# Transformer block with pooling, local attention, product-key experts and final norm

A Trainium2 kernel in Tile, and a series of changes to it. Each change is traced through the code, then its result is given.

The front part computes adaLN modulation rows, a normalised and transposed input, window pooling, local attention with context keys and an output projection, with the projections' fp32 operands split into high and low parts for three-term matmuls. The routing part finds the top 16 keys per half and head on the Vector engine, decodes them to expert indices and gates, and writes dense gate weights for 384 tokens to `w_dram`. The main loop runs 128 expert blocks for those tokens into six PSUM accumulators, while the other 128 tokens are served by 256 indirect gathers through the `gr` tag. Tiles share slots by tag, and Tile orders readers and writers from their accesses; from `tc.manual_schedule()` on, the code sets the instruction order. The end applies the gate row `g2row`, the residual and the final norm.

## The inputs

The reference program's inputs, by name, type and shape:

~~~text
x: float32 [1, 512, 1024]
c: float32 [1, 1024]
ctx: float32 [1, 256, 1024]
c_ctx: float32 [1024]
ada_w: float32 [1, 1024, 6144]
ada_b: float32 [1, 6144]
norm1_g: float32 [1, 1024]
w_in: float32 [1, 1024, 2048]
pool_w: float32 [1, 4, 128, 128]
pool_scale: float32 [1, 512]
na_rpb: float32 [1, 8, 15, 31]
w_out: float32 [1, 1024, 1024]
norm2_g: float32 [1, 1024]
peer_wq: float32 [1, 1024, 2048]
peer_keys: float32 [1, 8, 2, 128, 128]
peer_u: float32 [1, 16384, 1024]
peer_v: float32 [1, 16384, 1024]
final_g: float32 [1024]
~~~

## The kernel

This version passes the check below.

~~~python
from contextlib import ExitStack
import concourse.bass as bass
import concourse.tile as tile
from concourse import mybir
F32 = mybir.dt.float32
F32R = mybir.dt.float32r
BF = mybir.dt.bfloat16
F16 = mybir.dt.float16
I32 = mybir.dt.int32
U32 = mybir.dt.uint32
AF = mybir.ActivationFunctionType
OP = mybir.AluOpType
AX = mybir.AxisListType
P = 128
D = 1024
KC = D // P
SEQ = 512
CTX = 256
H = 8
NK = 128
TOPK = 16
EPS = 1e-6
NEG = -1e30
TD = 384
NAHEAD = 48
AH0 = 28
TW = 32
NTB = TD // TW
TB = 16
GSCALE = 32768.0
WCH = 4
SIZES = [16 // (a + 1) for a in range(16)]
STARTS = [sum(SIZES[:a]) for a in range(16)]
NCAND = sum(SIZES)
WINDOWS = (2, 4, 8, 16)
def build(tc, A, out, taps=None):
    nc = tc.nc
    es = ExitStack()
    with es:
        _build(tc, nc, es, A, out, taps or {})
def _build(tc, nc, es, A, out, taps):
    PS = bass.MemoryType.PSUM
    persist = es.enter_context(tc.tile_pool(name="persist", bufs=1))
    stream = es.enter_context(tc.tile_pool(name="stream", bufs=1))
    dram = es.enter_context(tc.tile_pool(name="dram", bufs=1, space=bass.MemoryType.DRAM))
    ps1 = es.enter_context(tc.tile_pool(name="ps1", bufs=2, space=PS))
    def tap(name, ap):
        if name in taps:
            nc.sync.dma_start(taps[name], ap)
    act = nc.scalar.activation
    def mm3(o, lh, ll, rh, rl, start, stop):
        nc.tensor.matmul(o, lh, rh, start=start, stop=False)
        nc.tensor.matmul(o, lh, rl, start=False, stop=False)
        nc.tensor.matmul(o, ll, rh, start=False, stop=stop)
    def split(x, hi, lo):
        act(hi, x, AF.Copy)
        nc.vector.tensor_sub(lo, x, hi.bitcast(F32))
    dma_engines = [nc.sync]
    def load_raw(src, eng=None):
        t = stream.tile([P, KC, 256], F32, tag="raw", name="raw", bufs=3)
        (eng or nc.sync).dma_start(t, src)
        return t
    def load_split(src):
        t = load_raw(src)
        hi = stream.tile([P, KC, 256], F32R, tag="whi", name="whi", bufs=2)
        lo = stream.tile([P, KC, 256], F32R, tag="wlo", name="wlo", bufs=2)
        split(t, hi, lo)
        return hi, lo
    identf = persist.tile([P, P], F32, name="identf")
    nc.sync.dma_start(identf, A["ident"])
    small = persist.tile([P, 68], F32, name="small")
    nc.sync.dma_start(small, A["small"])
    g1T, g2T, psc, adab = small[:, 0:8], small[:, 8:16], small[:, 16:20], small[:, 20:68]
    edge = persist.tile([P, 64], F32, name="edge")
    nc.sync.dma_start(edge, A["edge"])
    mhalf = persist.tile([P, 8], F32, name="mhalf")
    nc.vector.memset(mhalf, -0.5)
    xq = [persist.tile([P, D], F32, name=f"xq{t}") for t in range(4)]
    modT = persist.tile([P, 48, 2], F32, name="modT")
    front = ExitStack()
    fp = front.enter_context(tc.tile_pool(name="front", bufs=1))
    psf = front.enter_context(tc.tile_pool(name="psf", bufs=2, space=PS))
    ccr = fp.tile([P, 16], F32, name="ccr")
    nc.sync.dma_start(ccr, A["cc"])
    cc = persist.tile([P, KC, 2], F32, name="cc")
    ccf = cc.rearrange("p k c -> p (k c)")
    et = fp.tile([P, 16], F32, name="et")
    act(et, ccr, AF.Exp, scale=-1.0)
    nc.vector.tensor_scalar_add(et, et, 1.0)
    nc.vector.reciprocal(et, et)
    nc.vector.tensor_mul(ccf, ccr, et)
    ones = persist.tile([P, P], F32, name="ones")
    nc.vector.memset(ones, 1.0)
    def load_ada(c, kp):
        t = stream.tile([P, 2, D], F32, tag="raw", name="awr", bufs=3)
        nc.sync.dma_start(t, A["ada"][c, kp])
        return t
    def ada_pe(c):
        pts = [ps1.tile([P, 512], F32, tag="p1", name="pada") for _ in range(2)]
        for kp in range(4):
            w = load_ada(c, kp)
            for j in range(2):
                k = 2 * kp + j
                for n in range(2):
                    nc.tensor.matmul(pts[n][0:2, :], cc[:, k, :], w[:, j, n * 512:(n + 1) * 512],
                                     start=k == 0, stop=k == KC - 1)
        rows = [fp.tile([2, 512], F32, tag="pr", name="arow", bufs=3) for _ in range(2)]
        for n in range(2):
            act(rows[n], pts[n][0:2, :], AF.Copy)
        pt = psf.tile([P, 512], F32, tag="O", name="pada2")
        for k in range(KC):
            nc.tensor.transpose(pt[:, 2 * k:2 * k + 2], rows[k // 4][:, (k % 4) * P:(k % 4 + 1) * P], identf[0:2, 0:2])
        nc.vector.tensor_add(modT[:, 8 * c:8 * c + 8, :], pt[:, 0:16].rearrange("p (a c) -> p a c", c=2),
                             adab[:, 8 * c:8 * c + 8][:, :, None].to_broadcast([P, 8, 2]))
    def ada_dve(c, pool, tag, bufs):
        acc = pool.tile([P, D], F32, tag=tag, name="aacc", bufs=bufs)
        for kp in range(4):
            w = load_ada(c, kp)
            for j in range(2):
                k = 2 * kp + j
                if k == 0:
                    nc.vector.tensor_scalar(acc, w[:, j, :], cc[:, k, 0:1], None, op0=OP.mult)
                else:
                    nc.vector.scalar_tensor_tensor(acc, w[:, j, :], cc[:, k, 0:1], acc, op0=OP.mult, op1=OP.add)
        return acc
    def ada_col(c, acc):
        pt = ps1.tile([P, 512], F32, tag="p1", name="pcol")
        for k in range(KC):
            nc.tensor.matmul(pt[:, k:k + 1], acc[:, k * P:(k + 1) * P], ones[:, 0:1], start=True, stop=True)
        nc.vector.tensor_add(modT[:, 8 * c:8 * c + 8, 0], pt[:, 0:8], adab[:, 8 * c:8 * c + 8])
    def ada_row(c, acc, row, pool):
        for n in range(2):
            b = pool.tile([1, 512], F32, tag="pr" if pool is fp else "cand", name="brow", bufs=3 if pool is fp else 1)
            hs = slice(n * 512, (n + 1) * 512)
            nc.scalar.dma_start(b, A["ada_b"][c:c + 1, hs])
            nc.vector.tensor_add(acc[0:1, hs], acc[0:1, hs], b)
            pt = ps1.tile([P, 512], F32, tag="p1", name="prow")
            nc.tensor.matmul(pt, ones, acc[:, n * 512:(n + 1) * 512], start=True, stop=True)
            act(row[:, n * 512:(n + 1) * 512], pt, AF.Copy)
    ada_pe(0)
    ada_pe(1)
    for t in range(4):
        nc.scalar.dma_start(xq[t], A["x"][t * P:(t + 1) * P, :])
    cxt = []
    for t in range(2):
        c_ = fp.tile([P, D], F32, tag="cx", name="cx", bufs=2)
        nc.scalar.dma_start(c_, A["ctx"][t * P:(t + 1) * P, :])
        cxt.append(c_)
    am1 = fp.tile([P, KC, 2], F32, name="am1")
    nc.vector.tensor_scalar_add(am1, modT[:, 8:16, :], 1.0)
    nc.vector.tensor_mul(am1, am1, g1T[:, :, None].to_broadcast([P, KC, 2]))
    def rstd_of(x, pool):
        st = pool.tile([P, 2], F32, tag="st", name="st", bufs=4)
        scr = pool.tile([P, D], BF, tag="pool", name="sq", bufs=3)
        act(scr, x, AF.Square, accum_out=st[:, 0:1])
        nc.vector.tensor_scalar(st[:, 1:2], st[:, 0:1], 1.0 / D, EPS, op0=OP.mult, op1=OP.add)
        nc.gpsimd.tensor_tensor(st[:, 0:1], st[:, 1:2], mhalf[:, 0:1], op=OP.pow)
        return st[:, 0:1]
    def norm_T(tiles, a_of, b_of, hi, lo, runs, pool, pst, keep=None):
        n = len(tiles)
        dg = pool.tile([P, 4, P], F32, tag="pr", name="dg", bufs=3)
        for t, x in enumerate(tiles):
            r = rstd_of(x, pool)
            nc.vector.tensor_scalar(dg[:, t, :], identf, r, None, op0=OP.mult)
        for k in range(KC):
            pt = pst.tile([P, 512], F32, tag="T", name="pT")
            for t in range(n):
                nc.tensor.matmul(pt[:, t * P:(t + 1) * P], tiles[t][:, k * P:(k + 1) * P], dg[:, t, :],
                                 start=True, stop=True)
            tmp = pool.tile([P, 512], F32, tag="pr", name="htmp", bufs=3)
            for dst, src in runs:
                act(dst(tmp), src(pt), AF.Identity, bias=b_of(k), scale=a_of(k))
            w = n * P
            nc.vector.tensor_copy(hi[:, k, :w], tmp[:, :w])
            nc.vector.tensor_sub(lo[:, k, :w], tmp[:, :w], hi[:, k, :w].bitcast(F32))
            if keep is not None:
                keep(k, tmp)
    chi = fp.tile([P, KC, CTX], F32R, tag="m8", name="chi", bufs=2)
    clo = fp.tile([P, KC, CTX], F32R, tag="m8", name="clo", bufs=2)
    norm_T(cxt, lambda k: am1[:, k, 1:2], lambda k: modT[:, k, 1:2], chi, clo,
           [(lambda t: t[:, :CTX], lambda p: p[:, :CTX])], fp, psf)
    hhi = persist.tile([P, KC, SEQ], F32R, tag="hhi", name="hhi")
    hlo = persist.tile([P, KC, SEQ], F32R, tag="hlo", name="hlo")
    def edges(t):
        return t.rearrange("p (a c) -> p a c", c=64)[:, ::7, :]
    norm_T(xq, lambda k: am1[:, k, 0:1], lambda k: modT[:, k, 0:1], hhi, hlo,
           [(lambda t: t[:, 64:448], lambda p: p[:, 0:384]),
            (edges, lambda p: p[:, 384:512].rearrange("p (a c) -> p a c", c=64))], fp, psf)
    VN = [fp.tile([P, 512], F32, name=f"vn{t}") for t in range(6)]
    KT = [fp.tile([P, SEQ + CTX], F32, name=f"kT{j}") for j in range(4)]
    QZ = [fp.tile([P, 2, SEQ], F32, name=f"qz{j}") for j in range(4)]
    for j in range(4):
        nc.vector.memset(QZ[j][64:128, 0, :], 0.0)
        nc.vector.memset(QZ[j][0:64, 1, :], 0.0)
    xps = []
    for g in (4, 5, 6, 7, 2, 3, 0, 1):
        whi, wlo = load_split(A["w_in"][g])
        sec, half = divmod(g, 2)
        if sec == 3:
            for t in range(6):
                pt = psf.tile([P, 512], F32, tag="S", name="pz")
                sh, sl = (hhi, hlo) if t < 4 else (chi, clo)
                c0 = (t if t < 4 else t - 4) * P
                for k in range(KC):
                    mm3(pt[:, :256], sh[:, k, c0:c0 + P], sl[:, k, c0:c0 + P], whi[:, k, :], wlo[:, k, :],
                        k == 0, k == KC - 1)
                act(VN[t][:, half * 256:half * 256 + 256], pt[:, :256], AF.Copy)
            continue
        for j in range(2):
            jj = half * 2 + j
            cs = slice(j * P, (j + 1) * P)
            pt = psf.tile([P, 512], F32, tag="S", name="pz")
            for k in range(KC):
                mm3(pt, whi[:, k, cs], wlo[:, k, cs], hhi[:, k, :], hlo[:, k, :], k == 0, k == KC - 1)
            if sec == 2:
                act(KT[jj][:, :SEQ], pt, AF.Copy)
                pc = psf.tile([P, 512], F32, tag="O", name="pz2")
                for k in range(KC):
                    mm3(pc[:, :CTX], whi[:, k, cs], wlo[:, k, cs], chi[:, k, :], clo[:, k, :], k == 0, k == KC - 1)
                act(KT[jj][:, SEQ:], pc[:, :CTX], AF.Copy)
            elif sec == 1:
                for e in range(2):
                    r = slice(e * 64, e * 64 + 64)
                    act(QZ[jj][r, e, 0:384], pt[r, 64:448], AF.Copy, scale=0.125)
                    act(QZ[jj][r, e, 384:512].rearrange("p (a c) -> p a c", c=64), edges(pt[r, :]), AF.Copy, scale=0.125)
            else:
                xp = fp.tile([P, 528], F32, tag="xp", name="xp", bufs=4)
                nc.vector.memset(xp[:, 0:8], 0.0)
                nc.vector.memset(xp[:, 520:528], 0.0)
                act(xp[:, 8:520].rearrange("p (r c) -> p r c", c=64), pt.rearrange("p (c r) -> p r c", r=8), AF.Copy)
                xps.append(xp)
    mixh = persist.tile([P, KC, SEQ], F32R, tag="hhi", name="mixh")
    mixl = persist.tile([P, KC, SEQ], F32R, tag="hlo", name="mixl")
    def pooling(g, x):
        w = WINDOWS[g]
        pw = fp.tile([P, P], F32, tag="pw", name="pw", bufs=2)
        nc.scalar.dma_start(pw, A["pool_w"][g])
        s = fp.tile([P, 528], F32, tag="pool", name="pl", bufs=3)
        nc.vector.tensor_add(s[:, 1:528], x[:, 0:527], x[:, 1:528])
        lo_, hi_ = 1, 528
        step = 1
        while step * 2 < w:
            s2 = fp.tile([P, 528], F32, tag="pool", name="pl", bufs=3)
            a, b = lo_ + step, hi_ - step
            nc.vector.tensor_add(s2[:, a:b], s[:, a - step:b - step], s[:, a + step:b + step])
            s, lo_, hi_, step = s2, a, b, step * 2
        hw = w // 2
        nc.vector.tensor_mul(s[:, 8:8 + hw], s[:, 8:8 + hw], edge[:, g * 16:g * 16 + hw])
        nc.vector.tensor_mul(s[:, 520 - hw:520], s[:, 520 - hw:520], edge[:, g * 16 + 8:g * 16 + 8 + hw])
        po = fp.tile([P, 512], F32, tag="pool", name="po", bufs=3)
        sv = s[:, 8:520].rearrange("p (r c) -> p c r", c=64)
        xv = x[:, 8:520].rearrange("p (r c) -> p c r", c=64)
        pv = po.rearrange("p (c r) -> p c r", r=8)
        for d0, s0, n in ((0, 8, 48), (48, 0, 8), (56, 56, 8)):
            nc.vector.scalar_tensor_tensor(pv[:, d0:d0 + n, :], sv[:, s0:s0 + n, :], 1.0 / w, xv[:, s0:s0 + n, :],
                                           op0=OP.mult, op1=OP.subtract)
        pt = ps1.tile([P, 512], F32, tag="p1", name="pp")
        nc.tensor.matmul(pt, pw, po, start=True, stop=True)
        ps_ = fp.tile([P, 512], F32, tag="pool", name="psd", bufs=3)
        act(ps_, pt, AF.Copy, scale=psc[:, g:g + 1])
        nc.vector.tensor_copy(mixh[:, g, :], ps_)
        nc.vector.tensor_sub(mixl[:, g, :], ps_, mixh[:, g, :].bitcast(F32))
    for g in range(4):
        pooling(g, xps[g])
    g1row = persist.tile([P, D], F32, tag="row", name="g1row")
    ada_row(2, ada_dve(2, fp, "m8", 2), g1row, fp)
    ada_col(3, ada_dve(3, fp, "m8", 2))
    ada_col(4, ada_dve(4, fp, "m8", 2))
    a2 = persist.tile([P, KC], F32, name="a2")
    nc.vector.tensor_scalar_add(a2, modT[:, 32:40, 0], 1.0)
    nc.vector.tensor_mul(a2, a2, g2T)
    btile = []
    for i in range(2):
        b = fp.tile([P, 3, 256], F32, name=f"bt{i}")
        nc.vector.memset(b[:, 1, :], 0.0)
        btile.append(b)
    bts = {}
    def scores(h, b):
        kt, qs = KT[h // 2], QZ[h // 2][:, h % 2, b * P:(b + 1) * P]
        if b == 0:
            bts[h] = btile[h % 2]
            nc.scalar.dma_start(bts[h][:, ::2, :], A["bias"][h].rearrange("b p n -> p b n"))
        bt = bts[h]
        sp = psf.tile([P, 512], F32, tag="S", name="ps")
        if b < 3:
            nc.tensor.matmul(sp[:, 0:256], qs, kt[:, b * P:b * P + 256], start=True, stop=True)
            nc.tensor.matmul(sp[:, 256:512], qs, kt[:, SEQ:SEQ + CTX], start=True, stop=True)
            kb = [b, b + 1, 4, 5]
        else:
            nc.tensor.matmul(sp[:, 0:256], qs, kt[:, SEQ:SEQ + CTX], start=True, stop=True)
            nc.tensor.matmul(sp[:, 256:384], qs, kt[:, 0:P], start=True, stop=True)
            nc.tensor.matmul(sp[:, 384:512], qs, kt[:, 384:512], start=True, stop=True)
            kb = [4, 5, 0, 3]
        pr = fp.tile([P, 512], F32, tag="pr", name="pr", bufs=3)
        st = fp.tile([P, 4], F32, tag="ast", name="ast", bufs=6)
        bias_ap = bt[:, b // 3:b // 3 + 2, :].rearrange("p a n -> p (a n)")
        nc.vector.tensor_tensor_reduce(pr, sp, bias_ap, op0=OP.add, op1=OP.max, scale=1.0,
                                       scalar=-3.0e38, accum_out=st[:, 0:1])
        nc.vector.tensor_scalar(st[:, 1:2], st[:, 0:1], -1.0, None, op0=OP.mult)
        act(pr, pr, AF.Exp, bias=st[:, 1:2], accum_out=st[:, 2:3])
        nc.vector.reciprocal(st[:, 3:4], st[:, 2:3])
        nc.vector.tensor_scalar(pr, pr, st[:, 3:4], None, op0=OP.mult)
        return h, b, pr, kb
    def turn(h, b, pr, kb):
        tp = psf.tile([P, 512], F32, tag="T", name="tp")
        for j in range(4):
            nc.tensor.transpose(tp[:, j * P:(j + 1) * P], pr[:, j * P:(j + 1) * P], identf)
        pT = fp.tile([P, 528], F32, tag="pool", name="pT", bufs=3)[:, :512]
        nc.vector.tensor_copy(pT, tp) if b % 2 else act(pT, tp, AF.Copy)
        return h, b, pT, kb
    ops = {}
    def values(h, b, pT, kb):
        if h % 2 == 0 and b == 0:
            ops[h // 2] = psf.tile([P, 512], F32, tag="O", name="op")
        op = ops[h // 2]
        e = (h % 2) * 64
        for j in range(4):
            nc.tensor.matmul(op[e:e + 64, b * P:(b + 1) * P], VN[kb[j]][:, h * 64:(h + 1) * 64],
                             pT[:, j * P:(j + 1) * P], start=j == 0, stop=j == 3)
        if h % 2 == 1 and b == 3:
            k = 4 + h // 2
            act(mixh[:, k, :], op, AF.Copy)
            nc.vector.tensor_sub(mixl[:, k, :], op, mixh[:, k, :].bitcast(F32))
    q1, q2 = [], []
    for n in range(4 * H + 3):
        if n < 4 * H:
            q1.append(scores(n // 4, n % 4))
        if n >= 1 and q1 and (len(q1) > 2 or n >= 4 * H):
            q2.append(turn(*q1.pop(0)))
        if len(q2) > 1 or (n >= 4 * H and q2):
            values(*q2.pop(0))
    while q1:
        q2.append(turn(*q1.pop(0)))
    while q2:
        values(*q2.pop(0))
    for g in range(4):
        whi, wlo = load_split(A["w_out"][g])
        cs = slice(g * 256, (g + 1) * 256)
        for t in range(4):
            ts_ = slice(t * P, (t + 1) * P)
            pt = psf.tile([P, 512], F32, tag="S", name="po")
            for k in range(KC):
                mm3(pt[:, :256], mixh[:, k, ts_], mixl[:, k, ts_],
                    whi[:, k, :], wlo[:, k, :], k == 0, k == KC - 1)
            tmp = fp.tile([P, 512], F32, tag="pr", name="otmp", bufs=3)
            nc.vector.tensor_mul(tmp[:, :256], pt[:, :256], g1row[:, cs])
            nc.vector.tensor_add(xq[t][:, cs], xq[t][:, cs], tmp[:, :256])
    for t in range(4):
        tap(f"x1_{t}", xq[t])
    hhi = persist.tile([P, KC, SEQ], F32R, tag="hhi", name="h2hi")
    hlo = persist.tile([P, KC, SEQ], F32R, tag="hlo", name="h2lo")
    h2D = persist.tile([P, D], F32, tag="row", name="h2D")
    def keepD(k, tmp):
        pt = psf.tile([P, 512], F32, tag="O", name="pD")
        nc.tensor.transpose(pt[:, 0:P], tmp[:, 384:512], identf)
        act(h2D[:, k * P:(k + 1) * P], pt[:, 0:P], AF.Copy)
    norm_T(xq, lambda k: a2[:, k:k + 1], lambda k: modT[:, 24 + k, 0:1], hhi, hlo,
           [(lambda t: t, lambda p: p)], fp, psf, keepD)
    tap("h2D", h2D)
    front.close()
    late = es.enter_context(tc.tile_pool(name="late", bufs=1))
    ctx_manual = es.enter_context(tc.manual_schedule())
    w_dram = dram.tile([NTB, P, NK, TW], F32, name="w_dram")
    a_dram = dram.tile([NAHEAD // 2, P, 2, TD], F32, name="a_dram")
    srcs = [A["wq"][n] for n in range(8)] + [A["u4"][n] for n in range(NK // 2)]
    raws, parts = {}, {}
    def ld(n):
        if n < len(srcs):
            raws[n] = load_raw(srcs[n])
    def sp_w(n):
        if n < len(srcs):
            hi = stream.tile([P, KC, 256], F32R, tag="whi", name="whi", bufs=2)
            lo = stream.tile([P, KC, 256], F32R, tag="wlo", name="wlo", bufs=2)
            split(raws.pop(n), hi, lo)
            parts[n] = (hi, lo)
    def prod(n, half, cols):
        whi, wlo = parts[n]
        cs = slice(half * P, half * P + P)
        pt = ps1.tile([P, 512], F32, tag="p1", name="pa")
        for k in range(KC):
            mm3(pt[:, :cols], whi[:, k, cs], wlo[:, k, cs], hhi[:, k, :cols], hlo[:, k, :cols], k == 0, k == KC - 1)
        return pt
    route = ExitStack()
    kp = route.enter_context(tc.tile_pool(name="route", bufs=1))
    psk = route.enter_context(tc.tile_pool(name="psk", bufs=2, space=PS))
    rank = kp.tile([P, 32], F32, name="rank")
    nc.sync.dma_start(rank, A["rank"])
    rankb = kp.tile([P, 2, 16], F16, name="rankb")
    nc.vector.tensor_copy(rankb, rank.rearrange("p (a r) -> p a r", r=16))
    SV = [kp.tile([P, 16, 16], F32, name=f"sv{t}") for t in range(4)]
    SI = [kp.tile([P, 16, 16], U32, name=f"si{t}") for t in range(4)]
    TBS = (3, 0, 1, 2)
    score = ExitStack()
    qp = score.enter_context(tc.tile_pool(name="score", bufs=1))
    keyt, qts = {}, {}
    def wq_unit(hp):
        if hp % 2 == 0:
            keyt[hp // 2] = qp.tile([P, 2, NK], F32, tag="keys", name="keys", bufs=4)
            nc.sync.dma_start(keyt[hp // 2], A["keys"][:, hp:hp + 2, :])
        pt = prod(hp // 2, hp % 2, SEQ)
        qts[hp] = qp.tile([P, SEQ], F32, tag="qT", name="pqT", bufs=8)
        act(qts[hp], pt, AF.Copy)
    def topk_unit(q, t):
        sp = psk.tile([P, 512], F32, tag="S", name="psc")
        for j in range(4):
            hp = 4 * q + j
            nc.tensor.matmul(sp[:, j * P:(j + 1) * P], qts[hp][:, t * P:(t + 1) * P], keyt[hp // 2][:, hp % 2, :],
                             start=True, stop=True)
        sc = qp.tile([P, 4, NK], F32, tag="sc", name="sc", bufs=2)
        act(sc, sp.rearrange("p (a n) -> p a n", n=NK), AF.Copy)
        for j in range(4):
            hp = 4 * q + j
            nc.vector.max(SV[t][:, hp, 0:8], sc[:, j, :])
            nc.vector.max_index(SI[t][:, hp, 0:8], SV[t][:, hp, 0:8], sc[:, j, :])
            nc.vector.match_replace(sc[:, j, :], SV[t][:, hp, 0:8], sc[:, j, :], -3.4e38)
            nc.vector.max(SV[t][:, hp, 8:16], sc[:, j, :])
            nc.vector.max_index(SI[t][:, hp, 8:16], SV[t][:, hp, 8:16], sc[:, j, :])
    state = dict(ahead=0, pair=None)
    def ahead_unit():
        i = state["ahead"]
        if i >= NAHEAD:
            return
        state["ahead"] += 1
        n, e = divmod(i, 2)
        if e == 0:
            ld(8 + n + 3)
            sp_w(8 + n + 1)
            state["pair"] = late.tile([P, 2, TD], F32, tag="a2", name="apair", bufs=2)
        pt = prod(8 + n, e, TD)
        act(state["pair"][:, e, :], pt[:, :TD], AF.Gelu)
        if e == 1:
            nc.scalar.dma_start(a_dram[n], state["pair"])
    for n in range(3):
        ld(n)
    sp_w(0)
    for u in range(20):
        if u < 16:
            if u % 2 == 0:
                sp_w(u // 2 + 1)
                ld(u // 2 + 3)
            wq_unit(u)
        else:
            ahead_unit()
        if u >= 4:
            topk_unit((u - 4) // 4, TBS[(u - 4) % 4])
    score.close()
    wp_ = route.enter_context(tc.tile_pool(name="wbuild", bufs=1))
    iota = wp_.tile([P, NK, TB], F16, name="iota")
    nc.gpsimd.iota(iota, pattern=[[1, NK], [0, TB]], base=0, channel_multiplier=0,
                   allow_small_or_imprecise_dtypes=True)
    ED = persist.tile([P, P], I32, name="eD")
    GD = persist.tile([P, P], F32, name="gD")
    slots = {}
    def decode(t):
        sv4 = SV[t].rearrange("p (h s) k -> p h s k", s=2)
        cand = wp_.tile([P, H, NCAND], F32, tag="cand", name="cand", bufs=1)
        for a in range(8):
            n = SIZES[a]
            nc.vector.tensor_add(cand[:, :, STARTS[a]:STARTS[a] + n],
                                 sv4[:, :, 0, a:a + 1].to_broadcast([P, H, n]), sv4[:, :, 1, 0:n])
        nc.vector.tensor_add(cand[:, :, STARTS[8]:], sv4[:, :, 0, 8:16],
                             sv4[:, :, 1, 0:1].to_broadcast([P, H, 8]))
        tv = wp_.tile([P, H, 16], F32, tag="tv", name="tv", bufs=2)
        pos = wp_.tile([P, H, 16], U32, tag="pos", name="pos", bufs=2)
        for h in range(H):
            nc.vector.max(tv[:, h, 0:8], cand[:, h, :])
            nc.vector.max_index(pos[:, h, 0:8], tv[:, h, 0:8], cand[:, h, :])
            nc.vector.match_replace(cand[:, h, :], tv[:, h, 0:8], cand[:, h, :], -3.4e38)
            nc.vector.max(tv[:, h, 8:16], cand[:, h, :])
            nc.vector.max_index(pos[:, h, 8:16], tv[:, h, 8:16], cand[:, h, :])
            if h == 3:
                yield
        ge = wp_.tile([P, H, 16], F32, tag="ge", name="ge", bufs=2)
        gs = wp_.tile([P, H], F32, tag="gs", name="gs", bufs=2)
        nc.vector.tensor_sub(ge, tv, tv[:, :, 0:1].to_broadcast([P, H, 16]))
        act(ge, ge, AF.Exp)
        yield
        sib = wp_.tile([P, H, 2, 16], F16, tag="sib", name="sib", bufs=1)
        nc.vector.tensor_copy(sib.rearrange("p h s k -> p (h s) k"), SI[t])
        dsi = wp_.tile([P, H, 2, 16], F16, tag="dsi", name="dsi", bufs=1)
        nc.vector.tensor_copy(dsi[:, :, :, 0:1], sib[:, :, :, 0:1])
        nc.vector.tensor_sub(dsi[:, :, :, 1:16], sib[:, :, :, 1:16], sib[:, :, :, 0:15])
        posb = wp_.tile([P, H, 16], F16, tag="posb", name="posb", bufs=2)
        nc.vector.tensor_copy(posb, pos)
        B4 = [P, H, 16, 16]
        geb = wp_.tile(B4, F16, tag="ohi", name="geb", bufs=1)
        prd = wp_.tile(B4, F16, tag="G", name="prd", bufs=4)
        def tree(dst):
            n = 8
            while n > 1:
                nc.vector.tensor_add(prd[:, :, :, 0:n], prd[:, :, :, 0:n], prd[:, :, :, n:2 * n])
                n //= 2
            nc.vector.tensor_add(dst, prd[:, :, :, 0], prd[:, :, :, 1])
        nc.vector.tensor_tensor(geb, posb[:, :, :, None].to_broadcast(B4),
                                rankb[:, 0, None, None, :].to_broadcast(B4), op=OP.is_ge)
        nc.vector.tensor_mul(prd, geb, dsi[:, :, 0, None, :].to_broadcast(B4))
        iN = wp_.tile([P, H, 16], F32, tag="iN", name="iN", bufs=2)
        tree(iN)
        nc.vector.tensor_reduce(gs, ge, AX.X, OP.add)
        nc.vector.reciprocal(gs, gs)
        gate = GD.rearrange("p (h k) -> p h k", k=16) if t == 3 else ge
        nc.vector.tensor_mul(gate, ge, gs[:, :, None].to_broadcast([P, H, 16]))
        yield
        nc.vector.tensor_mul(prd, geb, rankb[:, 1, None, None, :].to_broadcast(B4))
        bN = wp_.tile([P, H, 16], F16, tag="bN", name="bN", bufs=2)
        tree(bN)
        nc.vector.tensor_sub(bN, posb, bN)
        yield
        nc.vector.tensor_tensor(geb, bN[:, :, :, None].to_broadcast(B4),
                                iota[:, None, None, 0:16, 0].to_broadcast(B4), op=OP.is_ge)
        nc.vector.tensor_mul(prd, geb, dsi[:, :, 1, None, :].to_broadcast(B4))
        jN = wp_.tile([P, H, 16], F32, tag="jN", name="jN", bufs=2)
        tree(jN)
        if t == 3:
            nc.vector.scalar_tensor_tensor(ED.rearrange("p (h k) -> p h k", k=16), iN, float(NK), jN,
                                           op0=OP.mult, op1=OP.add)
            tap("eD", ED)
            tap("gD", GD)
            yield
            return
        yield
        flat = lambda z: z.rearrange("p h k -> p (h k)")
        tp = psk.tile([P, 512], F32, tag="S", name="ptr")
        for j, z in enumerate((iN, jN, gate)):
            nc.tensor.transpose(tp[:, j * P:(j + 1) * P], flat(z), identf)
        sl = kp.tile([P, 4, P], F16, name=f"sl{t}")
        act(sl[:, 0:2, :], tp[:, 0:256].rearrange("p (a n) -> p a n", n=P), AF.Copy)
        gT = wp_.tile([P, P], F32, tag="gT", name="gT", bufs=2)
        act(gT, tp[:, 256:384], AF.Copy, scale=GSCALE)
        nc.vector.tensor_copy(sl[:, 2, :], gT)
        nc.vector.tensor_sub(sl[:, 3, :], gT, sl[:, 2, :])
        slots[t] = sl
    BSH = [P, NK, TB]
    stgs = {}
    def wbatch_dve(t, tb):
        sl = slots[t]
        def bc(m):
            return sl[:, m, None, tb * TB:(tb + 1) * TB].to_broadcast(BSH)
        ohi = wp_.tile(BSH, F16, tag="ohi", name="ohi", bufs=1)
        ohj = wp_.tile(BSH, F16, tag="ohj", name="ohj", bufs=2)
        nc.vector.tensor_tensor(ohi, iota, bc(0), op=OP.is_equal)
        nc.vector.tensor_tensor(ohj, iota, bc(1), op=OP.is_equal)
        G = []
        for m in range(2):
            gm = wp_.tile(BSH, F16, tag="G", name="gm", bufs=4)
            nc.vector.tensor_mul(gm, ohi, bc(2 + m))
            G.append(gm)
        return t, tb, ohj, G
    def wbatch_pe(t, tb, ohj, G):
        w, b = divmod(tb * TB, TW)
        if b == 0:
            stgs[0] = wp_.tile([P, NK, TW], F32, tag="stg", name="stg", bufs=2)
        stg = stgs[0]
        for q in range(TB // 4):
            wp = psk.tile([P, 4, P], F32, tag="W", name="wp", bufs=4)
            for x in range(4):
                for m in range(2):
                    nc.tensor.matmul(wp[:, x, :], ohj[:, :, q * 4 + x], G[m][:, :, q * 4 + x],
                                     start=m == 0, stop=m == 1)
            o0 = b + q * 4
            act(stg[:, :, o0:o0 + 4], wp.rearrange("p t i -> p i t"), AF.Copy, scale=1.0 / GSCALE)
        if b + TB == TW:
            nc.scalar.dma_start(w_dram[t * (P // TW) + w], stg)
    def wphase():
        pend = None
        for t in (0, 1, 2):
            for tb in range(P // TB):
                nxt = wbatch_dve(t, tb)
                if pend is not None:
                    wbatch_pe(*pend)
                pend = nxt
                yield
        wbatch_pe(*pend)
        yield
    for t in TBS:
        for _ in decode(t):
            ahead_unit()
    g2row = late.tile([P, D], F32, name="g2row")
    nstep = 3 * P // TB + 1
    for x, _ in enumerate(wphase()):
        while state["ahead"] < NAHEAD and (NAHEAD - state["ahead"]) > (NAHEAD - AH0) * (nstep - 1 - x) // nstep:
            ahead_unit()
    ada_row(5, ada_dve(5, wp_, "stg", 2), g2row, wp_)
    route.close()
    mp = es.enter_context(tc.tile_pool(name="mainp", bufs=1))
    psa = es.enter_context(tc.tile_pool(name="psa", bufs=1, space=PS))
    acc = [[psa.tile([P, 512], F32, name=f"acc{t}_{c}") for c in range(2)] for t in range(TD // P)]
    accD = mp.tile([P, D], F32, name="accD")
    nc.vector.memset(accD, 0.0)
    dots = persist.tile([P, P], F32, name="dots")
    wD = persist.tile([P, P], F32, name="wD")
    grows = {}
    gops = [("u", s) for s in range(P)] + [("v", s) for s in range(P)]
    def g_issue(m):
        if m < len(gops):
            kind, s = gops[m]
            r = mp.tile([P, D], F32, tag="gr", name="gr", bufs=4)
            nc.gpsimd.indirect_dma_start(out=r, out_offset=None, in_=A[kind],
                                         in_offset=bass.IndirectOffsetOnAxis(ap=ED[:, s:s + 1], axis=0))
            grows[m] = r
    def g_use(m):
        kind, s = gops[m]
        r = grows.pop(m)
        if kind == "u":
            j = mp.tile([P, D], BF, tag="junk", name="junk", bufs=1)
            nc.vector.scalar_tensor_tensor(j, r, 1.0, h2D, op0=OP.mult, op1=OP.mult, accum_out=dots[:, s:s + 1])
            if s % 16 == 15:
                c = slice(s - 15, s + 1)
                act(wD[:, c], dots[:, c], AF.Gelu)
                nc.vector.tensor_mul(wD[:, c], wD[:, c], GD[:, c])
        else:
            nc.vector.scalar_tensor_tensor(accD, r, wD[:, s:s + 1], accD, op0=OP.mult, op1=OP.add)
    na, nf = NAHEAD // WCH, (NK - NAHEAD) // WCH
    order = []
    ia = 0
    for f in range(nf):
        order.append(na + f)
        while ia < na and (ia + 1) * nf <= (f + 1) * na:
            order.append(ia)
            ia += 1
    order += list(range(ia, na))
    seq = [g * WCH + c for g in order for c in range(WCH)]
    fresh = [i // 2 for i in seq if i >= NAHEAD and i % 2 == 0]
    nxt_raw = {n: fresh[x + 2] if x + 2 < len(fresh) else None for x, n in enumerate(fresh)}
    wts, vrs, aps, avals, was, vs = {}, {}, {}, {}, {}, {}
    def m_w(x):
        if x < NK and x % WCH == 0:
            i = seq[x]
            wt = mp.tile([P, NTB, WCH, TW], F32, tag="wt", name="wt", bufs=2)
            nc.sync.dma_start(wt, w_dram[:, :, i:i + WCH, :].rearrange("b j i t -> j b i t"))
            for c in range(WCH):
                wts[i + c] = wt[:, :, c, :]
    def m_va(x):
        if x < NK and x % 2 == 0:
            i = seq[x]
            vr = mp.tile([P, 2, D], F32, tag="vraw", name="vraw", bufs=2)
            nc.sync.dma_start(vr, A["v"][i * P:(i + 2) * P, :].rearrange("(a p) d -> p a d", p=P))
            ap_ = None
            if i < NAHEAD:
                ap_ = late.tile([P, 2, TD], F32, tag="a2", name="apair2", bufs=2)
                nc.sync.dma_start(ap_, a_dram[i // 2])
            for e in range(2):
                vrs[i + e] = vr[:, e, :]
                if ap_ is not None:
                    avals[i + e] = ap_[:, e, :]
    def m_u(x):
        if x < NK and seq[x] >= NAHEAD and seq[x] % 2 == 0:
            n = seq[x] // 2
            if 8 + n not in raws:
                ld(8 + n)
            if nxt_raw[n] is not None and 8 + nxt_raw[n] not in raws:
                ld(8 + nxt_raw[n])
            if 8 + n not in parts:
                sp_w(8 + n)
    def m_a(x):
        if x < NK and seq[x] >= NAHEAD:
            i = seq[x]
            pt = prod(8 + i // 2, i % 2, TD)
            avals[i] = mp.tile([P, TD], F32, tag="a1", name="a1", bufs=3)
            act(avals[i], pt[:, :TD], AF.Gelu)
    def m_b(x):
        if x < NK:
            i = seq[x]
            wa = mp.tile([P, TD], F32, tag="wa", name="wa", bufs=2)
            wah = mp.tile([P, TD], F32R, tag="wah", name="wah", bufs=2)
            wal = mp.tile([P, TD], F32R, tag="wal", name="wal", bufs=2)
            nc.vector.tensor_mul(wa.rearrange("p (b t) -> p b t", t=TW),
                                 avals.pop(i).rearrange("p (b t) -> p b t", t=TW), wts.pop(i))
            vh = mp.tile([P, D], F32R, tag="vh", name="vh", bufs=2)
            vl = mp.tile([P, D], F32R, tag="vl", name="vl", bufs=2)
            act(wah, wa, AF.Copy)
            act(vh, vrs[i], AF.Copy)
            nc.vector.tensor_sub(vl, vrs.pop(i), vh.bitcast(F32))
            nc.vector.tensor_sub(wal, wa, wah.bitcast(F32))
            was[i] = (wah, wal)
            vs[i] = (vh, vl)
    def m_c(x):
        i = seq[x]
        wah, wal = was.pop(i)
        vh, vl = vs.pop(i)
        for t in range(TD // P):
            ts_ = slice(t * P, (t + 1) * P)
            for c in range(2):
                cs = slice(c * 512, (c + 1) * 512)
                mm3(acc[t][c], wah[:, ts_], wal[:, ts_], vh[:, cs], vl[:, cs], x == 0, x == NK - 1)
    gm = 0
    for m in range(3):
        g_issue(m)
    m_w(0)
    m_va(0)
    m_u(0)
    m_va(2)
    m_a(0)
    m_u(1)
    m_u(2)
    m_a(1)
    m_b(0)
    for x in range(NK):
        m_w(x + 4)
        m_va(x + 4)
        m_u(x + 3)
        m_a(x + 2)
        m_b(x + 1)
        while gm < len(gops) and gm * NK < (x + 1) * len(gops):
            g_issue(gm + 3)
            g_use(gm)
            gm += 1
        m_c(x)
    fgrow = mp.tile([P, 2, D], F32, tag="vraw", name="fgrow", bufs=2)[:, 0, :]
    nc.sync.dma_start(fgrow, bass.AP(tensor=A["fg"].tensor, offset=A["fg"].offset, ap=[[0, P], [1, D]]))
    for t in (3, 0, 1, 2):
        y = mp.tile([P, D], F32, tag="gr", name="y", bufs=4)
        if t == 3:
            nc.vector.tensor_mul(y, accD, g2row)
        else:
            for c in range(2):
                cs = slice(c * 512, (c + 1) * 512)
                nc.vector.tensor_mul(y[:, cs], acc[t][c], g2row[:, cs])
        nc.vector.tensor_add(y, y, xq[t])
        o = mp.tile([P, D], F32, tag="gr", name="o", bufs=4)
        r = rstd_of(y, mp)
        nc.vector.scalar_tensor_tensor(o, y, r, fgrow, op0=OP.mult, op1=OP.mult)
        nc.sync.dma_start(out[t * P:(t + 1) * P, :], o)
def _orders():
    import numpy as np
    tp = np.concatenate([np.arange(64, 448), np.arange(0, 64), np.arange(448, 512)])
    col, row = tp // 8, tp % 8
    return row * 64 + col
def _layout(inp):
    import numpy as np
    n = {k: np.asarray(v) for k, v in inp.items()}
    perm = _orders()
    f = np.float32
    def cols(w, g):
        return w.reshape(KC, P, -1, g).transpose(2, 1, 0, 3)
    def colv(v):
        return v.reshape(-1, P).T
    ql = np.arange(P)[:, None]
    kl = np.arange(256)[None, :]
    rpb = n["na_rpb"][0]
    dr = kl % 8 - ql % 8 + 7
    bias = np.full((H, 2, P, 256), NEG, f)
    dc = kl // 8 - ql // 8
    ok = (dc >= 0) & (dc < 16)
    qi, ki = np.nonzero(ok)
    bias[:, 0, qi, ki] = rpb[:, dr[qi, ki], (dc - 8 + 15)[qi, ki]]
    qc = np.where(ql < 64, ql // 8, 56 + (ql - 64) // 8)
    kc = np.where(kl < 128, kl // 8, 48 + (kl - 128) // 8)
    ok = (ql < 64) == (kl < 128)
    qi, ki = np.nonzero(ok)
    bias[:, 1, qi, ki] = rpb[:, dr[qi, ki], (kc - qc + 15)[qi, ki]]
    edge = np.ones((4, 16), f)
    for g, w in enumerate(WINDOWS):
        for t in range(w // 2):
            edge[g, t] = w / (t + w // 2)
            p = SEQ - w // 2 + t
            edge[g, 8 + t] = w / (SEQ - (p - w // 2))
    rank = np.zeros((2, 16), f)
    rank[0] = STARTS
    rank[1, 1:] = SIZES[:-1]
    small = np.zeros((P, 68), f)
    small[:, 0:8] = colv(n["norm1_g"][0])
    small[:, 8:16] = colv(n["norm2_g"][0])
    small[:, 16:20] = colv(n["pool_scale"][0])
    small[:, 20:68] = colv(n["ada_b"][0])
    cc = np.stack([colv(n["c"][0]), colv(n["c_ctx"])], axis=2).reshape(P, 16)
    a = {
        "x": n["x"][0][perm],
        "ctx": n["ctx"][0],
        "cc": cc,
        "small": small,
        "edge": np.broadcast_to(edge.reshape(1, 64), (P, 64)),
        "rank": np.broadcast_to(rank.reshape(1, 32), (P, 32)),
        "ident": np.eye(P, dtype=f),
        "ada": n["ada_w"][0].reshape(4, 2, P, 6, D).transpose(3, 0, 2, 1, 4),
        "ada_b": n["ada_b"][0].reshape(6, D),
        "w_in": cols(n["w_in"][0], 256),
        "w_out": cols(n["w_out"][0], 256),
        "wq": cols(n["peer_wq"][0], 256),
        "pool_w": n["pool_w"][0],
        "bias": bias,
        "keys": n["peer_keys"][0].reshape(16, NK, P).transpose(2, 0, 1),
        "u4": n["peer_u"][0].reshape(NK // 2, 256, KC, P).transpose(0, 3, 2, 1),
        "u": n["peer_u"][0],
        "v": n["peer_v"][0],
        "fg": n["final_g"].reshape(1, D),
    }
    return {k: np.ascontiguousarray(v) for k, v in a.items()}, perm
def make(arrays, taps=()):
    import concourse.bacc as _bacc
    nc = _bacc.Bacc("TRN2", target_bir_lowering=False, num_devices=1)
    A = {k: nc.dram_tensor("in_" + k, v.shape, mybir.dt.from_np(v.dtype), kind="ExternalInput").ap()
         for k, v in arrays.items()}
    out = nc.dram_tensor("out_0", (SEQ, D), F32, kind="ExternalOutput").ap()
    T = {k: nc.dram_tensor(k, s, dt, kind="ExternalOutput").ap() for k, s, dt in taps}
    with tile.TileContext(nc) as tc:
        build(tc, A, out, T)
    return nc
def kernel(**inputs):
    import numpy as np
    from concourse.bass_utils import run_bass_kernel_spmd as _run
    arrays, perm = _layout(inputs)
    nc = make(arrays)
    r = _run(nc, [{"in_" + k: v for k, v in arrays.items()}], core_ids=[0])
    got = r.results[0]["out_0"]
    res = np.empty((1, SEQ, D), np.float32)
    res[0, perm] = got
    return res
~~~

## The check

Each version is built for the chip and then run in the instruction-level simulator with its race detector on. The run must end, and the outputs must be finite and agree with the reference within bounds. A version can fail by a data race (a PSUM bank conflict among them), a semaphore race, a deadlock, NaN or inf, wrong values, a read of memory that it has not written, or a refusal by the build. The simulator fills memory that was never written with NaN and refuses most reads of bytes that still belong to an earlier tile. Tile gives a tile its slot at its first write; tiles of one tag take their slots in the order in which the code first writes them, while other ready work may be reordered; a deadlock over slots is found when the kernel is built.

## Change 1, to the kernel above

~~~diff
--- before.py
+++ after.py
@@ -400,6 +400,15 @@
         pt = prod(hp // 2, hp % 2, SEQ)
         qts[hp] = qp.tile([P, SEQ], F32, tag="qT", name="pqT", bufs=8)
         act(qts[hp], pt, AF.Copy)
+    def top16(rows):
+        for o in (0, 8):
+            for v, x, r in rows:
+                nc.vector.max(v[:, o:o + 8], r)
+            for v, x, r in rows:
+                nc.vector.max_index(x[:, o:o + 8], v[:, o:o + 8], r)
+            if o == 0:
+                for v, x, r in rows:
+                    nc.vector.match_replace(r, v[:, 0:8], r, -3.4e38)
     def topk_unit(q, t):
         sp = psk.tile([P, 512], F32, tag="S", name="psc")
         for j in range(4):
@@ -408,13 +417,7 @@
                              start=True, stop=True)
         sc = qp.tile([P, 4, NK], F32, tag="sc", name="sc", bufs=2)
         act(sc, sp.rearrange("p (a n) -> p a n", n=NK), AF.Copy)
-        for j in range(4):
-            hp = 4 * q + j
-            nc.vector.max(SV[t][:, hp, 0:8], sc[:, j, :])
-            nc.vector.max_index(SI[t][:, hp, 0:8], SV[t][:, hp, 0:8], sc[:, j, :])
-            nc.vector.match_replace(sc[:, j, :], SV[t][:, hp, 0:8], sc[:, j, :], -3.4e38)
-            nc.vector.max(SV[t][:, hp, 8:16], sc[:, j, :])
-            nc.vector.max_index(SI[t][:, hp, 8:16], SV[t][:, hp, 8:16], sc[:, j, :])
+        top16([(SV[t][:, 4 * q + j, :], SI[t][:, 4 * q + j, :], sc[:, j, :]) for j in range(4)])
     state = dict(ahead=0, pair=None)
     def ahead_unit():
         i = state["ahead"]
@@ -462,14 +465,8 @@
                              sv4[:, :, 1, 0:1].to_broadcast([P, H, 8]))
         tv = wp_.tile([P, H, 16], F32, tag="tv", name="tv", bufs=2)
         pos = wp_.tile([P, H, 16], U32, tag="pos", name="pos", bufs=2)
-        for h in range(H):
-            nc.vector.max(tv[:, h, 0:8], cand[:, h, :])
-            nc.vector.max_index(pos[:, h, 0:8], tv[:, h, 0:8], cand[:, h, :])
-            nc.vector.match_replace(cand[:, h, :], tv[:, h, 0:8], cand[:, h, :], -3.4e38)
-            nc.vector.max(tv[:, h, 8:16], cand[:, h, :])
-            nc.vector.max_index(pos[:, h, 8:16], tv[:, h, 8:16], cand[:, h, :])
-            if h == 3:
-                yield
+        top16([(tv[:, h, :], pos[:, h, :], cand[:, h, :]) for h in range(H)])
+        yield
         ge = wp_.tile([P, H, 16], F32, tag="ge", name="ge", bufs=2)
         gs = wp_.tile([P, H], F32, tag="gs", name="gs", bufs=2)
         nc.vector.tensor_sub(ge, tv, tv[:, :, 0:1].to_broadcast([P, H, 16]))
@@ -580,7 +577,6 @@
     for x, _ in enumerate(wphase()):
         while state["ahead"] < NAHEAD and (NAHEAD - state["ahead"]) > (NAHEAD - AH0) * (nstep - 1 - x) // nstep:
             ahead_unit()
-    ada_row(5, ada_dve(5, wp_, "stg", 2), g2row, wp_)
     route.close()
     mp = es.enter_context(tc.tile_pool(name="mainp", bufs=1))
     psa = es.enter_context(tc.tile_pool(name="psa", bufs=1, space=PS))
@@ -674,15 +670,40 @@
             nc.vector.tensor_sub(wal, wa, wah.bitcast(F32))
             was[i] = (wah, wal)
             vs[i] = (vh, vl)
-    def m_c(x):
-        i = seq[x]
-        wah, wal = was.pop(i)
-        vh, vl = vs.pop(i)
-        for t in range(TD // P):
+    def m_c(x, tbs):
+        wah, wal = was[seq[x]]
+        vh, vl = vs[seq[x]]
+        for t in tbs:
             ts_ = slice(t * P, (t + 1) * P)
             for c in range(2):
                 cs = slice(c * 512, (c + 1) * 512)
                 mm3(acc[t][c], wah[:, ts_], wal[:, ts_], vh[:, cs], vl[:, cs], x == 0, x == NK - 1)
+    alate = {}
+    def ada_use(x):
+        if x in alate:
+            k, w = alate.pop(x)
+            if k == 0:
+                nc.vector.tensor_scalar(g2row, w, cc[:, k, 0:1], None, op0=OP.mult)
+            else:
+                nc.vector.scalar_tensor_tensor(g2row, w, cc[:, k, 0:1], g2row, op0=OP.mult, op1=OP.add)
+    def ada_late(x):
+        k, r = divmod(x - 16, 2)
+        if r == 0 and 0 <= k < KC:
+            w = mp.tile([P, D], F32, tag="gr", name="awl", bufs=4)
+            nc.sync.dma_start(w, A["ada"][5, k // 2, :, k % 2, :])
+            alate[x + 1] = (k, w)
+        if x == 34:
+            for n in range(2):
+                hs = slice(n * 512, (n + 1) * 512)
+                b = mp.tile([1, 512], F32, tag="junk", name="brow", bufs=1)
+                nc.sync.dma_start(b, A["ada_b"][5:6, hs])
+                nc.vector.tensor_add(g2row[0:1, hs], g2row[0:1, hs], b)
+                pt = ps1.tile([P, 512], F32, tag="p1", name="prow")
+                nc.tensor.matmul(pt, ones, g2row[:, hs], start=True, stop=True)
+                act(g2row[:, hs], pt, AF.Copy)
+    gcost = [2 if i >= NAHEAD else 1 for i in seq]
+    gtot = sum(gcost[:-3])
+    gdone = 0
     gm = 0
     for m in range(3):
         g_issue(m)
@@ -701,11 +722,18 @@
         m_u(x + 3)
         m_a(x + 2)
         m_b(x + 1)
-        while gm < len(gops) and gm * NK < (x + 1) * len(gops):
+        ada_use(x)
+        gdone += gcost[x]
+        while gm < len(gops) and gm * gtot < gdone * len(gops):
             g_issue(gm + 3)
             g_use(gm)
             gm += 1
-        m_c(x)
+        ada_late(x)
+        if x < NK - 2:
+            m_c(x, (0, 1, 2))
+    for t in range(TD // P):
+        for x in (NK - 2, NK - 1):
+            m_c(x, (t,))
     fgrow = mp.tile([P, 2, D], F32, tag="vraw", name="fgrow", bufs=2)[:, 0, :]
     nc.sync.dma_start(fgrow, bass.AP(tensor=A["fg"].tensor, offset=A["fg"].offset, ap=[[0, P], [1, D]]))
     for t in (3, 0, 1, 2):
~~~

The change batches the top-16 selection by step in `top16`, moves the sixth adaLN row into the main loop through `ada_late` and `ada_use`, repaces the gathers by `gcost`, and defers the last two `m_c` steps. Two things are to be checked: whether every `awl` tile is read before the gathers need its `gr` slot, and whether the last two steps' `wah`, `wal`, `vh`, `vl` tiles stay live until `m_c`.

`gr` has four slots. Until the gathers run out, three gathered rows are unread between iterations, and `ada_late(x)`, after the gather loop, writes an `awl` into the fourth at x = 16, 18, …, 30. `ada_use` reads it one iteration later, in a line ahead of the next `g_issue(gm + 3)`, so the slot is released in time. The use with `k == 0` writes all of `g2row`; the eighth comes at x = 31, before the `x == 34` branch reads it. `gtot` is 208 - 3 = 205, so all 256 gathers finish by x = 124.

`wah`, `wal`, `vh` and `vl` have two slots each. `m_b(127)`, called at x = 126, takes the slots of step 125, whose `m_c` was issued one iteration earlier; `m_b(128)` does nothing. Steps 126 and 127 therefore stay live. Each `acc` bank receives 126 and then 127 without `start`, and by the Trainium skill's page "PSUM — Partial Sum Buffer" such matmuls add where the bits are set.

`top16` keeps each row's five steps in order and walks a list, so nothing is lost.

Verdict: it passes the check.

Result: the version passed the check.

## Change 2, on top of change 1

~~~diff
--- before.py
+++ after.py
@@ -722,13 +722,12 @@
         m_u(x + 3)
         m_a(x + 2)
         m_b(x + 1)
-        ada_use(x)
+        ada_late(x)
         gdone += gcost[x]
         while gm < len(gops) and gm * gtot < gdone * len(gops):
             g_issue(gm + 3)
             g_use(gm)
             gm += 1
-        ada_late(x)
         if x < NK - 2:
             m_c(x, (0, 1, 2))
     for t in range(TD // P):
~~~

The change puts `ada_late(x)` where the main loop called `ada_use(x)`, ahead of the gather loop, and drops the `ada_late(x)` call that followed it. Two things are to be checked: whether the four `gr` slots suffice with `awl` first written before `g_issue(gm + 3)`, and whether `g2row` holds the sum over all eight `awl` tiles when the `x == 34` branch reads it.

`gr` has four slots, and at x = 16 three gathered rows are unread when `ada_late(x)` writes `awl` into the fourth. No instruction reads that tile, so its release depends only on its own DMA, which waits for no later gather. `g_issue(gm + 3)` then gets the slot, and no circle forms.

`ada_late` stores each tile in `alate` under the keys 17, 19, …, 31. Only `ada_use` pops them, and only `ada_use` contains the `tensor_scalar` and `scalar_tensor_tensor` that put the sum into `g2row`. The replaced line was its sole call, so none of the eight products is issued.

At x = 34 with n = 0, the first instruction to touch `g2row` is `nc.vector.tensor_add(g2row[0:1, hs], g2row[0:1, hs], b)`. It reads partition 0, columns 0 to 511, which nothing has written. The `late` pool opens after `front.close()`, so those bytes still belong to a tile of the closed pool, and the read is refused. A run on a chip would be wrong too: the following matmul would sum stale bytes over 128 partitions into the gate row.

Verdict: it reads memory that it has not written, or goes out of bounds.

Result: the version read memory that it had not written, or went out of bounds.

~~~text
RuntimeError: Attempt to read data for sbuf tensor g2row_4734 (id: 487) accessed memory that's potentially conflicting with
  - cx_179 (line 146, 
~~~

## Change 3, on top of change 1

~~~diff
--- before.py
+++ after.py
@@ -465,8 +465,14 @@
                              sv4[:, :, 1, 0:1].to_broadcast([P, H, 8]))
         tv = wp_.tile([P, H, 16], F32, tag="tv", name="tv", bufs=2)
         pos = wp_.tile([P, H, 16], U32, tag="pos", name="pos", bufs=2)
-        top16([(tv[:, h, :], pos[:, h, :], cand[:, h, :]) for h in range(H)])
-        yield
+        for h in range(H):
+            nc.vector.max(tv[:, h, 0:8], cand[:, h, :])
+            nc.vector.max_index(pos[:, h, 0:8], tv[:, h, 0:8], cand[:, h, :])
+            nc.vector.match_replace(cand[:, h, :], tv[:, h, 0:8], cand[:, h, :], -3.4e38)
+            nc.vector.max(tv[:, h, 8:16], cand[:, h, :])
+            nc.vector.max_index(pos[:, h, 8:16], tv[:, h, 8:16], cand[:, h, :])
+            if h == 3:
+                yield
         ge = wp_.tile([P, H, 16], F32, tag="ge", name="ge", bufs=2)
         gs = wp_.tile([P, H], F32, tag="gs", name="gs", bufs=2)
         nc.vector.tensor_sub(ge, tv, tv[:, :, 0:1].to_broadcast([P, H, 16]))
~~~

The change replaces the `top16` call in `decode` with a row-by-row loop over the heads and moves the `yield` from after the selection to after head 3. Two things are to be checked: whether `cand`, `tv` and `pos` keep their contents while `ahead_unit` runs at that `yield`, and whether each row's first `max_index` reads `cand` before `match_replace` overwrites that row.

At the `yield` rows 0 to 3 of `tv` and `pos` are filled and rows 4 to 7 of `cand` are untouched. The caller then runs `ahead_unit`, which writes `raw`, `whi` and `wlo` in `stream`, `a2` in `late`, `p1` in PSUM and `a_dram`. `cand`, `tv` and `pos` have their own tags in `wp_`. The single `cand` slot is written again only by the next `decode`, which starts after this generator has ended. All three tiles therefore keep their bytes, and heads 4 to 7 continue on them. One `yield` replaces one, so each `decode` still hands over five times.

For every head the Vector engine is given `max`, `max_index`, `match_replace`, `max`, `max_index` in that order. The first `max_index` reads `cand[:, h, :]` before the in-place replacement, an order that Tile tracks as a write after a read of the same bytes. The second pair works on the replaced row. Columns 0:8 and 8:16 are written for all eight heads before `ge` reads `tv` and `posb` reads `pos`.

Verdict: it passes the check.

Result: the version passed the check.
